# A change to a kernel

A Trainium2 kernel in Tile. Each change is traced through the code before it is run; then its result is given, and at the end why.

## The inputs

From the reference program:

~~~python
D_MODEL = 1024
BATCH = 1
SEQ = 512
DEPTH = 1
N_HEADS = 8
HEAD_DIM = 64
N_KV = 2
GQA = N_HEADS // N_KV
CMP_BLOCK = 32
CMP_STRIDE = 16
SLC_BLOCK = 64
N_SLC = 16
WINDOW = 512
Q_BLOCK = 128
SLC_Q_BLOCK = 64
FORCE_SCORE = 1e4
SCALE = 1.0 / math.sqrt(HEAD_DIM)
CONV_WIDTH = D_MODEL
CONV_K = 3
D_FF = 4 * D_MODEL
EPS = 1e-6
NEG_INF = -1e30
QW = N_HEADS * HEAD_DIM
KVW = N_KV * HEAD_DIM
SPLITS = (QW, KVW, KVW, KVW, KVW, KVW, KVW, 3 * N_HEADS,
          CONV_WIDTH, CONV_WIDTH, CONV_WIDTH, D_MODEL, D_MODEL)
PROJ_WIDTH = sum(SPLITS)
SPLIT_POINTS = tuple(int(v) for v in np.cumsum(SPLITS)[:-1])
kernel_name = "hybrid_nsa_shortconv_gated_block"
_drawn_inputs = setup_inputs
def setup_inputs(seed: int = 0) -> dict:
    key = jax.random.key(seed)
    ks = jax.random.split(key, 16)
    nrm = jax.random.normal
    L = DEPTH
    return {
        "x": nrm(ks[0], (BATCH, SEQ, D_MODEL), jnp.float32),
        "norm1_g": 1.0 + 0.1 * nrm(ks[1], (L, D_MODEL), jnp.float32),
        "w_in": nrm(ks[2], (L, D_MODEL, PROJ_WIDTH), jnp.float32) * D_MODEL ** -0.5,
        "q_norm_g": 1.0 + 0.1 * nrm(ks[3], (L, HEAD_DIM), jnp.float32),
        "k_norm_g": 1.0 + 0.1 * nrm(ks[4], (L, 3, HEAD_DIM), jnp.float32),
        "cmp_pos_k": 0.1 * nrm(ks[5], (L, CMP_BLOCK, HEAD_DIM), jnp.float32),
        "cmp_pos_v": 0.1 * nrm(ks[6], (L, CMP_BLOCK, HEAD_DIM), jnp.float32),
        "w_cmp_k": nrm(ks[7], (L, CMP_BLOCK * HEAD_DIM, HEAD_DIM), jnp.float32) * (CMP_BLOCK * HEAD_DIM) ** -0.5,
        "w_cmp_v": nrm(ks[8], (L, CMP_BLOCK * HEAD_DIM, HEAD_DIM), jnp.float32) * (CMP_BLOCK * HEAD_DIM) ** -0.5,
        "conv_w": nrm(ks[9], (L, CONV_K, CONV_WIDTH), jnp.float32) * CONV_K ** -0.5,
        "w_branch_a": nrm(ks[10], (L, QW, D_MODEL), jnp.float32) * QW ** -0.5,
        "w_branch_b": nrm(ks[11], (L, CONV_WIDTH, D_MODEL), jnp.float32) * CONV_WIDTH ** -0.5,
        "w_out": nrm(ks[12], (L, D_MODEL, D_MODEL), jnp.float32) * D_MODEL ** -0.5,
        "norm2_g": 1.0 + 0.1 * nrm(ks[13], (L, D_MODEL), jnp.float32),
        "w_up": nrm(ks[14], (L, D_MODEL, D_FF), jnp.float32) * D_MODEL ** -0.5,
        "w_down": nrm(ks[15], (L, D_FF, D_MODEL), jnp.float32) * D_FF ** -0.5,
    }
def setup_inputs(seed=0):
    import zlib
    import numpy as np
    out = dict(_drawn_inputs(seed))
    spreads = {}
    factors = {'q_norm_g': 3.747, 'k_norm_g': 4.887, 'cmp_pos_k': 8.0}
    for name, (base, spread) in spreads.items():
        noise = np.random.default_rng([zlib.crc32(name.encode()), seed]).standard_normal(out[name].shape)
        drawn = base * np.exp(spread * noise) if base else spread * noise
        out[name] = __import__('jax').numpy.asarray(drawn.astype(out[name].dtype))
    for name, factor in factors.items():
        out[name] = (out[name] * factor).astype(out[name].dtype)
    return out
~~~

## The kernel

This version passes the check below.

~~~python
from contextlib import ExitStack
import concourse.bass as bass
import concourse.tile as tile
from concourse import mybir
F32 = mybir.dt.float32
F32R = mybir.dt.float32r
AF = mybir.ActivationFunctionType
ALU = mybir.AluOpType
AX = mybir.AxisListType
PSUM = bass.MemoryType.PSUM
P = 128
S = 512
DM = 1024
NH = 8
HD = 64
NT = S // P
NKO = DM // P
NFF = 4 * DM // P
EPS = 1e-6
NEG = -1.0e30
WMAX = 1024
Q0, KC0, VC0, KS0, VS0, KW0, VW0, G0 = 0, 512, 640, 768, 896, 1024, 1152, 1280
CB0, CC0, CX0, GA0, GB0 = 1304, 2328, 3352, 4376, 5400
C_POSK, C_POSV, C_GQ, C_GK, C_CW = 0, 16, 32, 33, 36
C_QS, C_SL, C_ID, C_DD, C_DC, C_MK = 60, 68, 76, 204, 716, 844
C_ALL = 972
class Weights:
    def __init__(self, nc, raw, hl, flat, sizes):
        self.nc, self.raw, self.hl, self.flat = nc, raw, hl, flat
        self.sizes = sizes
        self.offs = [0]
        for n in sizes:
            self.offs.append(self.offs[-1] + P * n)
        self.loaded = {}
        self.parts = {}
        self.nl = 0
        self.step = 0
        self.ns = 0
    def load_to(self, i):
        while self.nl <= min(i, len(self.sizes) - 1):
            k, n = self.nl, self.sizes[self.nl]
            t = self.raw.tile([P, WMAX], F32, name="w_raw", tag="w_raw")
            src = self.flat[self.offs[k] : self.offs[k] + P * n].rearrange("(p n) -> p n", p=P)
            self.nc.sync.dma_start(t[:, :n], src)
            self.loaded[k] = t
            self.nl += 1
    def split_step(self):
        nc, k = self.nc, self.ns
        if k >= len(self.sizes):
            return
        n = self.sizes[k]
        if self.step == 0:
            self.load_to(k)
            hi = self.hl.tile([P, WMAX], F32R, name="w_hi", tag="w_hi")
            lo = self.hl.tile([P, WMAX], F32R, name="w_lo", tag="w_lo")
            self.parts[k] = (hi, lo)
        hi, lo = self.parts[k]
        t = self.loaded[k]
        v = slice(0, n // 2) if self.step < 2 else slice(n // 2, n)
        if self.step % 2 == 0:
            nc.scalar.activation(hi[:, v], t[:, v], AF.Copy)
        else:
            nc.vector.tensor_tensor(lo[:, v], t[:, v], hi[:, v].bitcast(F32), ALU.subtract)
        self.step = (self.step + 1) % 4
        if self.step == 0:
            self.loaded.pop(k)
            self.ns += 1
            self.load_to(self.ns + 2)
    def split_to(self, i):
        while self.ns <= min(i, len(self.sizes) - 1):
            self.split_step()
    def get(self, i):
        self.split_to(i)
        return self.parts[i]
def layer(tc, flat, sizes, x, cst, wck, wcv, g1, g2, out):
    nc = tc.nc
    top = ExitStack()
    def pool(name, bufs=1, psum=False, side=None):
        kw = dict(name=name, bufs=bufs, reuse_waits="tile")
        if psum:
            kw["space"] = PSUM
        if side:
            kw["side"] = side
        es = ExitStack()
        p = es.enter_context(tc.tile_pool(**kw))
        return p, es.close
    top.enter_context(tc.manual_schedule())
    cp, close_cp = pool("cp")
    wraw, close_wraw = pool("wraw", 3)
    whl, close_whl = pool("whl", 4)
    xtp, close_xtp = pool("xtp")
    qkv, close_qkv = pool("qkv")
    sp, close_sp = pool("sp", side="right")
    pre, close_pre = pool("pre")
    ps_t, close_ps_t = pool("ps_t", 2, psum=True, side="left")
    ps_tr, close_ps_tr = pool("ps_tr", 2, psum=True, side="left")
    ps_acc, close_ps_acc = pool("ps_acc0", 4, psum=True, side="left")
    W = Weights(nc, wraw, whl, flat, sizes)
    xs = [sp.tile([P, DM], F32, name=f"x{c}") for c in range(NT)]
    g1b = sp.tile([P, DM], F32, name="g1b")
    cs = cp.tile([P, C_ALL], F32, name="cs")
    warm = cp.tile([P, 1], F32, name="warm")
    nc.vector.memset(warm, 1.0)
    nc.scalar.activation(warm, warm, AF.Sqrt)
    def load_x(c):
        nc.sync.dma_start(xs[c], x[c * P : (c + 1) * P, :])
    for b in range(2):
        nc.sync.dma_start(xs[0][:, b * 512 : b * 512 + 512], x[0:P, b * 512 : b * 512 + 512])
    nc.sync.dma_start(g1b, g1.partition_broadcast(P))
    nc.scalar.dma_start(cs[:, C_ID : C_ID + P], cst[:, C_ID : C_ID + P])
    W.load_to(1)
    load_x(1)
    W.load_to(2)
    wck_t = pre.tile([P, 16, HD], F32, name="wck_t")
    wcv_t = pre.tile([P, 16, HD], F32, name="wcv_t")
    ident = cs[:, C_ID : C_ID + P]
    junk = sp.tile([P, DM], F32, name="junk")
    st1 = cp.tile([P, NT], F32, name="st1")
    xh = xtp.tile([P, NKO, S], F32R, name="xh")
    xl = xtp.tile([P, NKO, S], F32R, name="xl")
    def rms_scale(dst, ss, n):
        nc.vector.tensor_scalar(dst, ss, 1.0 / n, EPS, op0=ALU.mult, op1=ALU.add)
        nc.scalar.activation(dst, dst, AF.Sqrt)
        nc.vector.reciprocal(dst, dst)
    def norm_chunk(c):
        ss = st1[:, c : c + 1]
        if c == 0:
            nc.scalar.activation(junk[:, :512], xs[c][:, :512], AF.Square, accum_out=ss)
            nc.vector.tensor_tensor_reduce(
                junk[:, 512:], xs[c][:, 512:], xs[c][:, 512:], 1.0, 0.0,
                op0=ALU.mult, op1=ALU.add, accum_out=warm,
            )
            nc.vector.tensor_tensor(ss, ss, warm, ALU.add)
        else:
            nc.scalar.activation(junk, xs[c], AF.Square, accum_out=ss)
        rms_scale(ss, ss, DM)
        for b in range(2):
            v = slice(b * 512, b * 512 + 512)
            nc.vector.scalar_tensor_tensor(
                xs[c][:, v], xs[c][:, v], ss, g1b[:, v], op0=ALU.mult, op1=ALU.mult
            )
    def transpose_chunk(psp, src, hi, lo, c):
        for kk in range(2):
            pt = psp.tile([P, 4, P], F32, name="ptr", tag="tr")
            for k in range(4):
                ko = 4 * kk + k
                nc.tensor.transpose(pt[:, k, :], src[:, ko * P : (ko + 1) * P], ident)
            h = hi[:, 4 * kk : 4 * kk + 4, c * P : (c + 1) * P]
            nc.scalar.activation(h, pt, AF.Copy)
            nc.vector.tensor_tensor(
                lo[:, 4 * kk : 4 * kk + 4, c * P : (c + 1) * P], pt, h.bitcast(F32), ALU.subtract
            )
    def mm3(ps, a, b, start, stop):
        nc.tensor.matmul(ps, a[0], b[0], start=start, stop=False)
        nc.tensor.matmul(ps, a[0], b[1], start=False, stop=False)
        nc.tensor.matmul(ps, a[1], b[0], start=False, stop=stop)
    q_sb = pre.tile([P, NT, 512], F32, name="q_sb")
    q_ss = cp.tile([P, NT, NH], F32, name="q_ss")
    sq = pre.tile([P, 512], F32, name="sq")
    norm_chunk(0)
    W.split_to(0)
    transpose_chunk(ps_tr, xs[0], xh, xl, 0)
    load_x(2)
    load_x(3)
    nc.sync.dma_start(cs[:, :C_ID], cst[:, :C_ID])
    nc.sync.dma_start(cs[:, C_ID + P :], cst[:, C_ID + P :])
    nc.sync.dma_start(wck_t, wck.rearrange("p (l e) -> p l e", e=HD))
    nc.sync.dma_start(wcv_t, wcv.rearrange("p (l e) -> p l e", e=HD))
    W.split_to(1)
    norm_chunk(1)
    W.split_to(3)
    def xpart(ko, c):
        t = slice(c * P, (c + 1) * P)
        return xh[:, ko, t], xl[:, ko, t]
    for c in range(NT):
        ps = ps_acc.tile([P, 512], F32, name="acc", tag="acc")
        for kp in range(4):
            hi, lo = W.get(kp)
            for k in range(2):
                ko = 2 * kp + k
                w = slice(k * 512, (k + 1) * 512)
                mm3(ps, xpart(ko, c), (hi[:, w], lo[:, w]), ko == 0, ko == NKO - 1)
            if kp == 1 and c + 1 < NT:
                transpose_chunk(ps_tr, xs[c + 1], xh, xl, c + 1)
                if c + 2 < NT:
                    norm_chunk(c + 2)
            if c == NT - 1 and kp < 3:
                W.split_to(4 + kp)
        nc.scalar.activation(q_sb[:, c, :], ps, AF.Copy)
        nc.scalar.activation(sq, ps, AF.Square)
        nc.vector.tensor_reduce(
            q_ss[:, c, :], sq.rearrange("p (h d) -> p h d", d=HD), AX.X, ALU.add
        )
    rms_scale(q_ss, q_ss, HD)
    for c in range(NT):
        v = q_sb[:, c, :].rearrange("p (h d) -> p h d", d=HD)
        (nc.gpsimd if c % 2 else nc.vector).tensor_tensor(
            v, v, q_ss[:, c, :].unsqueeze(2).to_broadcast([P, NH, HD]), ALU.mult
        )
    close_sp()
    zp, close_zp = pool("zp", side="right")
    cvp, close_cvp = pool("cvp", 2, side="right")
    items = []
    pos = [0]
    due = []
    def later(k, fn):
        due.append((pos[0] + k, fn))
    def slot():
        pos[0] += 1
        for d in [d for d in due if d[0] <= pos[0]]:
            due.remove(d)
            d[1]()
        if items and items[0][0] <= pos[0]:
            items.pop(0)[1]()
    def drain():
        while items or due:
            slot()
    def tile_t(ci, rhs, nko, psp, tag="acc"):
        ps = psp.tile([P, S], F32, name="acc", tag=tag)
        tile_t_into(ps, ci, rhs, nko)
        return ps
    def tile_t_into(ps, ci, rhs, nko, n0=0, n1=S, ahead=2):
        hi, lo = W.get(ci)
        for ko in range(nko):
            w = slice(ko * P, (ko + 1) * P)
            mm3(
                ps[:, n0:n1],
                (hi[:, w], lo[:, w]),
                (rhs[0][:, ko, n0:n1], rhs[1][:, ko, n0:n1]),
                ko == 0,
                ko == nko - 1,
            )
            if W.ns <= ci + ahead and ko % 2 == 0:
                W.split_step()
            slot()
        W.split_to(ci + ahead)
    KAB = {}
    for nm in ("ka", "kb", "va", "vb"):
        KAB[nm] = pre.tile([P, 8, 2, 32], F32, name=nm)
        if nm[1] == "b":
            nc.gpsimd.memset(KAB[nm][:, :, :, 31:32], 0.0)
    def cmp_rows(ps, nm, cpos):
        k = 0
        for half, ab in enumerate("ab"):
            dst = KAB[nm + ab]
            n = 32 - half
            for g in range(2):
                for par in range(2):
                    o = slice(par * HD, (par + 1) * HD)
                    src = ps[g * HD : (g + 1) * HD, :].rearrange(
                        "d (c l two) -> d two l c", two=2, l=8
                    )[:, par, :, half:]
                    pp = cs[o, cpos + 8 * half : cpos + 8 * half + 8]
                    k += 1
                    later(k // 2, lambda d=dst[o, :, g, 0:n], src=src, pp=pp, n=n: nc.vector.tensor_tensor(
                        d, src, pp.unsqueeze(2).to_broadcast([HD, 8, n]), ALU.add
                    ))
    ci = 4
    ps = tile_t(ci, (xh, xl), NKO, ps_t)
    ci += 1
    cmp_rows(ps, "k", C_POSK)
    kn = pre.tile([P, NT, 4, 2, HD], F32, name="kn")
    k_ss = cp.tile([P, NT, 4], F32, name="k_ss")
    gates = cp.tile([P, NT, 24], F32, name="gates")
    V = qkv.tile([P, NT, 4, 2, HD], F32R, name="V")
    KS1 = [qkv.tile([P, S], F32R, name=f"KS1_{i}") for i in range(4)]
    KS2 = [qkv.tile([P, S], F32R, name=f"KS2_{i}") for i in range(4)]
    QS = [qkv.tile([P, S], F32R, name=f"QS_{h}") for h in range(NH)]
    gq8 = cp.tile([P, NH], F32, name="gq8")
    nc.vector.tensor_scalar(
        gq8, cs[:, C_QS : C_QS + NH], cs[:, C_GQ : C_GQ + 1], None, op0=ALU.mult
    )
    def q_item(hp):
        pt = ps_tr.tile([P, 4, P], F32, name="ptr", tag="tr")
        for c in range(NT):
            nc.tensor.transpose(pt[:, c, :], q_sb[:, c, hp * P : (hp + 1) * P], ident)
        flat_pt = pt.rearrange("p c t -> p (c t)")
        for e in range(2):
            h = 2 * hp + e
            a, b = slice(e * HD, (e + 1) * HD), slice((1 - e) * HD, (2 - e) * HD)
            sc = gq8[a, h : h + 1]
            nc.scalar.activation(QS[h][a, :], flat_pt[a, :], AF.Copy, scale=sc)
            nc.vector.scalar_tensor_tensor(
                QS[h][b, :], flat_pt[a, :], sc, QS[h][a, :].bitcast(F32),
                op0=ALU.mult, op1=ALU.subtract,
            )
    def k_item(i):
        pt = ps_tr.tile([P, 4, P], F32, name="ptr", tag="tr")
        for c in range(NT):
            nc.tensor.transpose(
                pt[:, c, :], kn[:, c, i, :, :].rearrange("p a d -> p (a d)"), ident
            )
        flat_pt = pt.rearrange("p c t -> p (c t)")
        sc = cs[:, C_GK + 1 + i // 2 : C_GK + 2 + i // 2]
        nc.scalar.activation(KS1[i], flat_pt, AF.Copy, scale=sc)
        nc.vector.scalar_tensor_tensor(
            KS2[i], flat_pt, sc, KS1[i].bitcast(F32), op0=ALU.mult, op1=ALU.subtract
        )
    kcn = cp.tile([64, 2, HD], F32, name="kcn")
    vcn = cp.tile([64, 2, HD], F32R, name="vcn")
    kc_ss = cp.tile([64, 1], F32, name="kc_ss")
    KC = qkv.tile([P, 2, 2, 32], F32R, name="KC")
    VC = qkv.tile([P, 2, 2, HD], F32R, name="VC")
    def compress(ps, nm, w):
        for l in range(16):
            src = KAB[nm + "ab"[l // 8]][:, l % 8, :, :].rearrange("p g c -> p (g c)")
            nc.tensor.matmul(ps, src, w[:, l, :], start=(l == 0), stop=(l == 15))
    def cmp_k():
        ps = ps_tr.tile([P, S], F32, name="ptr", tag="tr")
        compress(ps[:64, :HD], "k", wck_t)
        nc.scalar.activation(kcn[:, 0, :], ps[:64, :HD], AF.Square, accum_out=kc_ss)
        rms_scale(kc_ss, kc_ss, HD)
        for a in range(2):
            nc.vector.tensor_scalar(kcn[:, a, :], ps[:64, :HD], kc_ss, None, op0=ALU.mult)
    def cmp_v():
        ps = ps_tr.tile([P, S], F32, name="ptr", tag="tr")
        compress(ps[:64, :HD], "v", wcv_t)
        nc.scalar.activation(vcn[:, 0, :], ps[:64, :HD], AF.Copy)
        nc.vector.tensor_tensor(
            vcn[:, 1, :], ps[:64, :HD], vcn[:, 0, :].bitcast(F32), ALU.subtract
        )
        for g in range(2):
            for r in range(4):
                dst = VC[32 * r : 32 * r + 32, g, :, :]
                src = vcn[32 * g : 32 * g + 32, :, :].bitcast(F32)
                if r % 2:
                    nc.vector.tensor_copy(dst, src)
                else:
                    nc.scalar.activation(dst, src, AF.Copy)
    def cmp_kt():
        pt = ps_tr.tile([P, 4, P], F32, name="ptr", tag="tr")
        nc.tensor.transpose(pt[:, 0, :64], kcn.rearrange("p a d -> p (a d)"), ident[:64, :64])
        sc = cs[:, C_GK : C_GK + 1]
        src = pt[:, 0, :64].rearrange("p (g c) -> p g c", g=2)
        nc.scalar.activation(KC[:, :, 0, :], src, AF.Copy, scale=sc)
        nc.vector.scalar_tensor_tensor(
            KC[:, :, 1, :], src, sc, KC[:, :, 0, :].bitcast(F32), op0=ALU.mult, op1=ALU.subtract
        )
    def kv_gemm(ci):
        acc = [ps_acc.tile([P, 512], F32, name="acc", tag="acc") for _ in range(NT)]
        for kp in range(4):
            hi, lo = W.get(ci + kp)
            W.split_to(ci + kp + 2)
            for k in range(2):
                ko = 2 * kp + k
                w = slice(k * 268, (k + 1) * 268)
                for c in range(NT):
                    mm3(acc[c][:, :268], xpart(ko, c), (hi[:, w], lo[:, w]), ko == 0, ko == NKO - 1)
                slot()
        return acc
    p0 = pos[0]
    for hp in range(4):
        items.append((p0 + 1 + 2 * hp, lambda hp=hp: q_item(hp)))
    items.append((p0 + 11, cmp_k))
    items.append((p0 + 23, cmp_kt))
    acc = kv_gemm(ci)
    ci += 4
    for c in range(NT):
        kraw = acc[c][:, :256].rearrange("p (b d) -> p b d", d=HD)
        nc.scalar.activation(sq[:, :256], acc[c][:, :256], AF.Square)
        nc.scalar.activation(kn[:, c, :, 0, :], kraw, AF.Copy)
        nc.scalar.activation(gates[:, c, 0:12], acc[c][:, 256:268], AF.Copy)
        nc.vector.tensor_reduce(
            k_ss[:, c, :], sq[:, :256].rearrange("p (b d) -> p b d", d=HD), AX.X, ALU.add
        )
    rms_scale(k_ss, k_ss, HD)
    for c in range(NT):
        r = k_ss[:, c, :].unsqueeze(2).to_broadcast([P, 4, HD])
        nc.vector.tensor_tensor(kn[:, c, :, 1, :], kn[:, c, :, 0, :], r, ALU.mult)
        nc.gpsimd.tensor_tensor(kn[:, c, :, 0, :], kn[:, c, :, 0, :], r, ALU.mult)
    ps = tile_t(ci, (xh, xl), NKO, ps_t)
    ci += 1
    cmp_rows(ps, "v", C_POSV)
    kt = items.pop()
    for i in range(4):
        items.append((p0 + 16 + 2 * i, lambda i=i: k_item(i)))
    items.append(kt)
    items.append((p0 + 24, cmp_v))
    acc = kv_gemm(ci)
    ci += 4
    for c in range(NT):
        vraw = acc[c][:, :256].rearrange("p (b d) -> p b d", d=HD)
        nc.scalar.activation(gates[:, c, 12:24], acc[c][:, 256:268], AF.Copy)
        nc.scalar.activation(V[:, c, :, 0, :], vraw, AF.Copy)
        nc.vector.tensor_tensor(
            V[:, c, :, 1, :], vraw, V[:, c, :, 0, :].bitcast(F32), ALU.subtract
        )
    drain()
    close_ps_acc()
    close_pre()
    ps_sc, close_ps_sc = pool("ps_sc", 3, psum=True, side="left")
    ps_pv, close_ps_pv = pool("ps_pv", 1, psum=True, side="left")
    ap, close_ap = pool("att")
    pcs = [ap.tile([P, NH, 32], F32, name=f"pc{c}") for c in range(NT)]
    pct = [[ap.tile([P, S], F32R, name=f"pct{g}{i}") for i in range(2)] for g in range(2)]
    pbuf = [
        [ap.tile([P, P * (c + 1)], F32, name=f"p{b}_{c}") for c in range(NT)] for b in range(2)
    ]
    ptb = [[ap.tile([P, 1408], F32R, name=f"pt{b}{i}") for i in range(2)] for b in range(2)]
    for t in ptb[0] + ptb[1]:
        nc.gpsimd.memset(t[:, 0:P].bitcast(F32), 0.0)
    nc.scalar.activation(gates, gates, AF.Exp, scale=-1.0)
    nc.vector.tensor_scalar(gates, gates, 1.0, None, op0=ALU.add)
    nc.vector.reciprocal(gates, gates)
    cst_s = cp.tile([P, NT, NH], F32, name="cst_s")
    def cmp_scores(c):
        t = slice(c * P, (c + 1) * P)
        ps = ps_sc.tile([P, NH, 2, 32], F32, name="scc", tag="sc")
        for h in range(NH):
            g = h // 4
            nc.tensor.matmul(
                ps[:, h, :, :], QS[h][:, t], KC[:, g, :, :].rearrange("p a c -> p (a c)"),
                start=True, stop=True,
            )
        pc = pcs[c]
        s = cst_s[:, c, :]
        dc = cs[:, C_DC + 32 * c : C_DC + 32 * c + 32].unsqueeze(1).to_broadcast([P, NH, 32])
        mk = cs[:, C_MK + 32 * c : C_MK + 32 * c + 32].unsqueeze(1).to_broadcast([P, NH, 32])
        sl = cs[:, C_SL : C_SL + NH].unsqueeze(2).to_broadcast([P, NH, 32])
        sb = s.unsqueeze(2).to_broadcast([P, NH, 32])
        nc.vector.tensor_tensor(pc, ps[:, :, 0, :], dc, ALU.add)
        nc.vector.tensor_tensor(pc, ps[:, :, 1, :], pc, ALU.add)
        nc.vector.tensor_reduce(s, pc, AX.X, ALU.max)
        nc.gpsimd.tensor_tensor(pc, pc, sb, ALU.subtract)
        nc.gpsimd.tensor_tensor(pc, pc, sl, ALU.mult)
        def second():
            nc.scalar.activation(pc, pc, AF.Exp)
            nc.gpsimd.tensor_tensor(pc, pc, mk, ALU.mult)
        def third():
            nc.vector.tensor_reduce(s, pc, AX.X, ALU.add)
            nc.vector.tensor_scalar(s, s, 1.0e-30, None, op0=ALU.max)
            nc.vector.reciprocal(s, s)
            nc.vector.tensor_tensor(s, s, gates[:, c, 0:NH], ALU.mult)
            nc.gpsimd.tensor_tensor(pc, pc, sb, ALU.mult)
        later(3, second)
        later(6, third)
    def cmp_pt(g):
        pt = ps_tr.tile([P, 4, P], F32, name="ptr", tag="tr")
        for c in range(NT):
            nc.tensor.transpose(
                pt[:, c, :], pcs[c][:, 4 * g : 4 * g + 4, :].rearrange("p r c -> p (r c)"), ident
            )
        flat_pt = pt.rearrange("p c t -> p (c t)")
        hi, lo = pct[g]
        nc.scalar.activation(hi, flat_pt, AF.Copy)
        nc.vector.tensor_tensor(lo, flat_pt, hi.bitcast(F32), ALU.subtract)
    units = [(h, br) for h in range(NH) for br in range(2)]
    nst = cp.tile([P, 2, 2, NT], F32, name="nst")
    oT = zp.tile([P, 4, S], F32, name="oT")
    pv_now = [None]
    def u_scores(u, c):
        h, br = units[u]
        i = br * 2 + h // 4
        p = pbuf[u % 2]
        mn, sm = nst[:, u % 2, 0, :], nst[:, u % 2, 1, :]
        n = P * (c + 1)
        nn = max(n, 256)
        t = slice(c * P, (c + 1) * P)
        ps = ps_sc.tile([P, S], F32, name="sc", tag="sc")
        nc.tensor.matmul(ps[:, :nn], QS[h][:, t], KS1[i][:, :nn], start=True, stop=False)
        nc.tensor.matmul(ps[:, :nn], QS[h][:, t], KS2[i][:, :nn], start=False, stop=True)
        dd = cs[:, C_DD + S - n : C_DD + S]
        nc.vector.tensor_tensor_reduce(
            p[c], ps[:, :n], dd, -(2.0 ** -(h + 1)), 3.0e38,
            op0=ALU.add, op1=ALU.min, accum_out=mn[:, c : c + 1],
        )
        def expo():
            nc.scalar.activation(
                p[c], p[c], AF.Exp, scale=-1.0, bias=mn[:, c : c + 1], accum_out=sm[:, c : c + 1]
            )
        def norm():
            r = sm[:, c : c + 2]
            nc.vector.tensor_scalar(r, r, 1.0e-30, None, op0=ALU.max)
            nc.vector.reciprocal(r, r)
            nc.vector.tensor_tensor(r, r, gates[:, c : c + 2, (br + 1) * NH + h], ALU.mult)
            for k in (c + 1, c):
                nc.gpsimd.tensor_scalar(
                    p[k], p[k], sm[:, k : k + 1], 1.0, op0=ALU.mult, op1=ALU.mult
                )
        later(1, expo)
        if c % 2 == 0:
            later(3, norm)
    PT_AT = {3: 128, 2: 256, 1: 512, 0: 896}
    def u_trans(u, grp):
        p = pbuf[u % 2]
        pth, ptl = ptb[u % 2]
        pt = ps_tr.tile([P, S], F32, name="ptu", tag="tr")
        n = 0
        for j in grp:
            for c in range(j, NT):
                nc.tensor.transpose(pt[:, n : n + P], p[c][:, j * P : (j + 1) * P], ident)
                n += P
        at = slice(PT_AT[grp[0]], PT_AT[grp[0]] + n)
        nc.scalar.activation(pth[:, at], pt[:, :n], AF.Copy)
        later(1, lambda: nc.vector.tensor_tensor(
            ptl[:, at], pt[:, :n], pth[:, at].bitcast(F32), ALU.subtract
        ))
    def u_pv(u, js):
        h, br = units[u]
        g = h // 4
        pth, ptl = ptb[u % 2]
        if br == 0 and js[0] == 0:
            pv_now[0] = ps_pv.tile([P, S], F32, name="pv", tag="pv")
        pv = pv_now[0]
        for j in js:
            at, q0 = (0, 256) if j == 3 else (PT_AT[j], j * P)
            w = S - q0
            v = V[:, j, br * 2 + g, :, :].rearrange("p a d -> p (a d)")
            nc.tensor.matmul(
                pv[:, q0:], v, pth[:, at : at + w], start=(br == 0 and j == 0), stop=False
            )
            nc.tensor.matmul(
                pv[:HD, q0:], v[:, :HD], ptl[:, at : at + w], start=False, stop=False
            )
    def u_fin(u):
        h = units[u][0]
        g, r = h // 4, h % 4
        pv = pv_now[0]
        rr = slice(32 * r, 32 * r + 32)
        v = VC[rr, g, :, :].rearrange("p a d -> p (a d)")
        chi, clo = pct[g]
        nc.tensor.matmul(pv[:HD, :], v[:, :HD], clo[rr, :], start=False, stop=False)
        nc.tensor.matmul(pv, v, chi[rr, :], start=False, stop=True)
        up = cvp.tile([HD, S], F32, name="pv_up", tag="pv_up", bufs=1)
        nc.scalar.activation(up, pv[HD:, :], AF.Copy)
        nc.vector.tensor_tensor(
            oT[(h % 2) * HD : (h % 2 + 1) * HD, h // 2, :], pv[:HD, :], up, ALU.add
        )
    nu = len(units)
    seq = []
    for u in range(nu + 2):
        s = [lambda c=c, u=u: u_scores(u, c) for c in (3, 2, 1, 0)] if u < nu else []
        t, f = [], []
        if 1 <= u <= nu:
            t = [lambda g=g, v=u - 1: u_trans(v, g) for g in ((3, 2), (1,), (0,))]
        if u >= 2:
            f = [lambda j=j, v=u - 2: u_pv(v, j) for j in ((0, 1), (2, 3))]
            if units[u - 2][1]:
                f.append(lambda v=u - 2: u_fin(v))
        for k in range(4):
            seq += s[k : k + 1]
            if k:
                seq += t[k - 1 : k]
            if u < 2 and k % 2:
                seq.append(lambda c=2 * u + k // 2: cmp_scores(c))
        seq += f[:2]
        if u == 3:
            seq += [lambda g=g: cmp_pt(g) for g in range(2)]
        seq += f[2:]
    step = (3 * NKO * NKO - 14) / len(seq)
    items.extend((pos[0] + 5 + int(i * step), x) for i, x in enumerate(seq))
    z = zp.tile([P, NKO, S], F32, name="z")
    us = [cvp.tile([P, S + 2], F32, name=f"u{b}", bufs=1) for b in range(2)]
    for u in us:
        nc.gpsimd.memset(u[:, 0:2], 0.0)
    for j in range(NKO):
        u = us[j % 2]
        cw = [cs[:, C_CW + 3 * j + k : C_CW + 3 * j + k + 1] for k in range(3)]
        c_sb = cvp.tile([P, S], F32, name="c_sb", tag="c_sb", bufs=1)
        y = cvp.tile([P, S], F32, name="y", tag="y", bufs=1)
        ps_c = tile_t(ci, (xh, xl), NKO, ps_t)
        later(1, lambda c_sb=c_sb, ps=ps_c: nc.scalar.activation(c_sb, ps, AF.Copy))
        ps_x = tile_t(ci + 1, (xh, xl), NKO, ps_t)
        def conv_u(u=u, y=y, c_sb=c_sb, ps=ps_x, cw=cw):
            nc.vector.tensor_tensor(u[:, 2:], ps, c_sb, ALU.mult)
            nc.gpsimd.tensor_scalar(y, u[:, 2:], cw[2], 1.0, op0=ALU.mult, op1=ALU.mult)
        def conv_y(k, u=u, y=y, cw=cw):
            nc.vector.scalar_tensor_tensor(
                y, u[:, k : k + S], cw[k], y, op0=ALU.mult, op1=ALU.add
            )
        later(1, conv_u)
        later(4, lambda f=conv_y: f(1))
        later(6, lambda f=conv_y: f(0))
        ps_b = tile_t(ci + 2, (xh, xl), NKO, ps_t)
        later(1, lambda j=j, y=y, ps=ps_b: nc.vector.tensor_tensor(z[:, j, :], ps, y, ALU.mult))
        ci += 3
    drain()
    for f in (close_ps_pv, close_ps_sc, close_ap, close_cvp, close_qkv):
        f()
    bp, close_bp = pool("bp")
    zh = bp.tile([P, NKO, S], F32R, name="zh")
    zl = bp.tile([P, NKO, S], F32R, name="zl")
    oh = bp.tile([P, 4, S], F32R, name="oh")
    ol = bp.tile([P, 4, S], F32R, name="ol")
    mp, close_mp = pool("mp", side="right")
    mh = mp.tile([P, NKO, S], F32R, name="mh")
    ml = mp.tile([P, NKO, S], F32R, name="ml")
    gp, close_gp = pool("gp", 2)
    def split(hi, lo, src):
        nc.scalar.activation(hi, src, AF.Copy)
        nc.vector.tensor_tensor(lo, src, hi.bitcast(F32), ALU.subtract)
    for n in range(NKO):
        sg = []
        for i in range(2):
            ps = tile_t(ci, (xh, xl), NKO, ps_t)
            s = gp.tile([P, S], F32, name=f"sg{i}", tag=f"sg{i}")
            nc.scalar.activation(s, ps, AF.Sigmoid)
            sg.append(s)
            ci += 1
            if n == 0 and i == 0:
                for k in range(4):
                    split(oh[:, k, :], ol[:, k, :], oT[:, k, :])
            if n == 0 and i == 1:
                for k in range(NKO):
                    split(zh[:, k, :], zl[:, k, :], z[:, k, :])
        ps = tile_t(ci, (oh, ol), 4, ps_t)
        nc.vector.tensor_tensor(sg[0], ps, sg[0], ALU.mult)
        ps = tile_t(ci + 1, (zh, zl), NKO, ps_t)
        nc.vector.tensor_tensor(sg[1], ps, sg[1], ALU.mult)
        nc.vector.tensor_tensor(sg[0], sg[0], sg[1], ALU.add)
        split(mh[:, n, :], ml[:, n, :], sg[0])
        ci += 2
    for f in (close_gp, close_bp, close_xtp):
        f()
    hp_, close_hp = pool("hp")
    hh = hp_.tile([P, NKO, S], F32R, name="hh")
    hl = hp_.tile([P, NKO, S], F32R, name="hl")
    x1 = [hp_.tile([P, DM], F32, name=f"x1_{c}") for c in range(NT)]
    np_, close_np = pool("np")
    g2b = np_.tile([P, DM], F32, name="g2b")
    junk2 = np_.tile([P, 512], F32, name="junk2")
    hn = [np_.tile([P, DM], F32, name=f"hn{b}") for b in range(2)]
    st2 = cp.tile([P, NT, 2], F32, name="st2")
    for c in range(NT):
        nc.scalar.dma_start(x1[c], x[c * P : (c + 1) * P, :])
    nc.scalar.dma_start(g2b, g2.partition_broadcast(P))
    ps_acc, close_ps_acc = pool("ps_acc3", 4, psum=True, side="left")
    def part(t, ko, c):
        s = slice(c * P, (c + 1) * P)
        return t[0][:, ko, s], t[1][:, ko, s]
    def res_add(c, nh, ps):
        v = x1[c][:, nh * 512 : (nh + 1) * 512]
        nc.vector.tensor_tensor(v, ps, v, ALU.add)
        return v
    def tok_gemm(ci, act, koff, after, tok_outer):
        if not tok_outer:
            acc = [ps_acc.tile([P, 512], F32, name="acc", tag="acc") for _ in range(NT)]
            for kp in range(4):
                hi, lo = W.get(ci + kp)
                W.split_to(ci + kp + 2)
                for k in range(2):
                    ko = 2 * kp + k
                    w = slice(k * 512, (k + 1) * 512)
                    for c in range(NT):
                        mm3(acc[c], part(act, koff + ko, c), (hi[:, w], lo[:, w]),
                            ko == 0, ko == NKO - 1)
                        if ko == NKO - 1:
                            after(c, acc[c])
        else:
            for c in range(NT):
                ps = ps_acc.tile([P, 512], F32, name="acc", tag="acc")
                for kp in range(4):
                    hi, lo = W.get(ci + kp)
                    for k in range(2):
                        ko = 2 * kp + k
                        w = slice(k * 512, (k + 1) * 512)
                        mm3(ps, part(act, koff + ko, c), (hi[:, w], lo[:, w]),
                            ko == 0, ko == NKO - 1)
                    if c == NT - 1:
                        W.split_to(ci + 4 + kp)
                after(c, ps)
    def o_first(c, ps):
        v = res_add(c, 0, ps)
        nc.scalar.activation(junk2, v, AF.Square, accum_out=st2[:, c, 0:1])
    def o_second(c, ps):
        v = res_add(c, 1, ps)
        nc.scalar.activation(junk2, v, AF.Square, accum_out=st2[:, c, 1:2])
        r = st2[:, c, 0:1]
        nc.vector.tensor_tensor(r, r, st2[:, c, 1:2], ALU.add)
        rms_scale(r, r, DM)
        nc.vector.scalar_tensor_tensor(hn[c % 2], x1[c], r, g2b, op0=ALU.mult, op1=ALU.mult)
        if c > 0:
            transpose_chunk(ps_tr, hn[(c - 1) % 2], hh, hl, c - 1)
    tok_gemm(ci, (mh, ml), 0, o_first, False)
    tok_gemm(ci + 4, (mh, ml), 0, o_second, True)
    ci += 8
    close_mp()
    close_zp()
    up, close_up = pool("up", 2)
    rp, close_rp = pool("rp", 2)
    def new_act():
        return (
            up.tile([P, NKO, S], F32R, name="uh", tag="uh"),
            up.tile([P, NKO, S], F32R, name="ul", tag="ul"),
        )
    def act_evac(ps, act, f):
        r = rp.tile([P, S], F32, name="r", tag="r")
        nc.scalar.activation(r, ps, AF.Relu)
        nc.vector.scalar_tensor_tensor(r, ps, 0.0, r, op0=ALU.max, op1=ALU.mult)
        split(act[0][:, f, :], act[1][:, f, :], r)
    def up_group(ci, act, f0=0):
        for f in range(f0, 8):
            act_evac(tile_t(ci + f, (hh, hl), NKO, ps_t), act, f)
    act = new_act()
    pss = [ps_acc.tile([P, S], F32, name="acc", tag="acc") for _ in range(4)]
    for half in range(2):
        for f in range(4):
            tile_t_into(
                pss[f], ci + f, (hh, hl), NKO, n0=256 * half, n1=256 * half + 256, ahead=0
            )
            if half:
                W.split_to(ci + 4 + f)
                act_evac(pss[f], act, f)
        if half == 0:
            transpose_chunk(ps_tr, hn[(NT - 1) % 2], hh, hl, NT - 1)
    up_group(ci, act, 4)
    ci += 8
    def add_evac(nh):
        def f(c, ps):
            res_add(c, nh, ps)
        return f
    def out_evac(nh):
        def f(c, ps):
            v = res_add(c, nh, ps)
            nc.sync.dma_start(out[c * P : (c + 1) * P, nh * 512 : (nh + 1) * 512], v)
        return f
    for g in range(4):
        nxt = None
        if g < 3:
            nxt = new_act()
            up_group(ci, nxt)
            ci += 8
        for nh in range(2):
            last = g == 3
            tok_gemm(ci, act, 0, (out_evac if last else add_evac)(nh), last and nh == 1)
            ci += 4
        act = nxt
    for f in (close_rp, close_up, close_np, close_hp, close_ps_acc, close_ps_tr, close_ps_t, close_whl, close_wraw, close_cp):
        f()
    top.close()
def _chunks(w_in, w_a, w_b, w_out, w_up, w_down):
    import numpy as np
    out = []
    def add(m):
        k, n = m.shape
        out.append(np.ascontiguousarray(m.reshape(k // P, P, n).transpose(1, 0, 2)).reshape(P, -1))
    def cols(w, c0, n=P):
        return w[:, c0 : c0 + n]
    for kp in range(4):
        add(w_in[256 * kp : 256 * kp + 256, Q0 : Q0 + 512])
    for c0, a, b, g in ((KC0, KS0, KW0, G0), (VC0, VS0, VW0, G0 + 12)):
        add(cols(w_in, c0))
        m = np.concatenate([cols(w_in, a), cols(w_in, b), cols(w_in, g, 12)], axis=1)
        for kp in range(4):
            add(m[256 * kp : 256 * kp + 256])
    for j in range(NKO):
        for c0 in (CC0, CX0, CB0):
            add(cols(w_in, c0 + j * P))
    for n in range(NKO):
        add(cols(w_in, GA0 + n * P))
        add(cols(w_in, GB0 + n * P))
        add(cols(w_a, n * P))
        add(cols(w_b, n * P))
    for nh in range(2):
        for kp in range(4):
            add(w_out[256 * kp : 256 * kp + 256, 512 * nh : 512 * nh + 512])
    def up(g):
        for f in range(8):
            add(cols(w_up, (8 * g + f) * P))
    def down(g):
        for nh in range(2):
            for kp in range(4):
                r0 = g * DM + 256 * kp
                add(w_down[r0 : r0 + 256, 512 * nh : 512 * nh + 512])
    up(0)
    for g in range(4):
        if g < 3:
            up(g + 1)
        down(g)
    sizes = [a.shape[1] for a in out]
    return np.concatenate([a.reshape(-1) for a in out]), sizes
def _constants():
    import numpy as np
    f = np.float32
    h = np.arange(NH)
    qs = np.broadcast_to(2.0 ** (h - 2.0), (P, NH)).astype(f)
    sl = np.broadcast_to(2.0 ** -(h + 1.0), (P, NH)).astype(f)
    p = np.arange(P)[:, None]
    c = np.arange(S)[None, :]
    dist = p - (c - 384)
    dd = np.where(dist >= 0, -dist, NEG).astype(f)
    t = np.arange(NT)[None, :, None] * P + np.arange(P)[:, None, None]
    cb = np.arange(32)[None, None, :]
    dist = t - (cb * 16 + 31)
    ok = (dist >= 0) & (cb < 31)
    dc = np.where(ok, -dist, NEG).astype(f).reshape(P, -1)
    mk = ok.astype(f).reshape(P, -1)
    return qs, sl, np.eye(P, dtype=f), dd, dc, mk
def kernel(**inputs):
    import numpy as np
    import concourse.bacc as bacc
    from concourse.bass_utils import run_bass_kernel_spmd
    a = {k: np.asarray(v) for k, v in inputs.items()}
    flat, sizes = _chunks(
        a["w_in"][0], a["w_branch_a"][0], a["w_branch_b"][0], a["w_out"][0], a["w_up"][0], a["w_down"][0]
    )
    def pos(m):
        return m.reshape(16, 2, HD).transpose(1, 2, 0).reshape(P, 16)
    def wc(m):
        return np.ascontiguousarray(m.reshape(16, P, HD).transpose(1, 0, 2)).reshape(P, 16 * HD)
    gq = np.tile(a["q_norm_g"][0], 2).reshape(P, 1)
    gk = np.tile(a["k_norm_g"][0].T, (2, 1))
    cw = a["conv_w"][0].reshape(3, NKO, P).transpose(2, 1, 0).reshape(P, 24)
    cst = np.concatenate(
        [pos(a["cmp_pos_k"][0]), pos(a["cmp_pos_v"][0]), gq, gk, cw, *_constants()], axis=1
    )
    assert cst.shape == (P, C_ALL)
    arrays = {
        "w_flat": flat,
        "x_in": np.ascontiguousarray(a["x"][0]),
        "cst": np.ascontiguousarray(cst),
        "wck": wc(a["w_cmp_k"][0]),
        "wcv": wc(a["w_cmp_v"][0]),
        "g1": np.ascontiguousarray(a["norm1_g"][0]),
        "g2": np.ascontiguousarray(a["norm2_g"][0]),
    }
    nc = bacc.Bacc("TRN2", target_bir_lowering=False, num_devices=1)
    t = {k: nc.dram_tensor(k, v.shape, F32, kind="ExternalInput").ap() for k, v in arrays.items()}
    out = nc.dram_tensor("y_out", (S, DM), F32, kind="ExternalOutput").ap()
    with tile.TileContext(nc) as tc:
        layer(tc, t["w_flat"], sizes, t["x_in"], t["cst"], t["wck"], t["wcv"], t["g1"], t["g2"], out)
    r = run_bass_kernel_spmd(nc, [arrays], core_ids=[0])
    return r.results[0]["y_out"].reshape(1, S, DM)
~~~

## The check

Each version is built for the chip and then run in the instruction-level simulator with its race detector on. The run must end, and the outputs must be finite and agree with the reference within bounds. A version can fail by a data race, a semaphore race, a deadlock, NaN or inf, wrong values, a read of memory that it has not written, or a refusal by the build. The simulator fills memory that was never written with NaN and refuses most reads of bytes that still belong to an earlier tile. Tile gives a tile its slot at its first write; tiles of one tag take their slots in the order in which the code first writes them, while other ready work may be reordered; a deadlock over slots is found when the kernel is built.

## Change 1, to the kernel above

~~~diff
--- before.py
+++ after.py
@@ -22,8 +22,8 @@
 Q0, KC0, VC0, KS0, VS0, KW0, VW0, G0 = 0, 512, 640, 768, 896, 1024, 1152, 1280
 CB0, CC0, CX0, GA0, GB0 = 1304, 2328, 3352, 4376, 5400
 C_POSK, C_POSV, C_GQ, C_GK, C_CW = 0, 16, 32, 33, 36
-C_QS, C_SL, C_ID, C_DD, C_DC, C_MK = 60, 68, 76, 204, 716, 844
-C_ALL = 972
+C_QS, C_SL, C_ID, C_DD, C_DR, C_DC, C_MK = 60, 68, 76, 204, 716, 1228, 1356
+C_ALL = 1484
 class Weights:
     def __init__(self, nc, raw, hl, flat, sizes):
         self.nc, self.raw, self.hl, self.flat = nc, raw, hl, flat
@@ -263,8 +263,8 @@
     k_ss = cp.tile([P, NT, 4], F32, name="k_ss")
     gates = cp.tile([P, NT, 24], F32, name="gates")
     V = qkv.tile([P, NT, 4, 2, HD], F32R, name="V")
-    KS1 = [qkv.tile([P, S], F32R, name=f"KS1_{i}") for i in range(4)]
-    KS2 = [qkv.tile([P, S], F32R, name=f"KS2_{i}") for i in range(4)]
+    KS1 = [qkv.tile([P, 2 * S], F32R, name=f"KS1_{i}") for i in range(2)]
+    KS2 = [qkv.tile([P, 2 * S], F32R, name=f"KS2_{i}") for i in range(2)]
     QS = [qkv.tile([P, S], F32R, name=f"QS_{h}") for h in range(NH)]
     gq8 = cp.tile([P, NH], F32, name="gq8")
     nc.vector.tensor_scalar(
@@ -285,16 +285,20 @@
                 op0=ALU.mult, op1=ALU.subtract,
             )
     def k_item(i):
+        br, g = i // 2, i % 2
         pt = ps_tr.tile([P, 4, P], F32, name="ptr", tag="tr")
         for c in range(NT):
             nc.tensor.transpose(
-                pt[:, c, :], kn[:, c, i, :, :].rearrange("p a d -> p (a d)"), ident
+                pt[:, c if br else NT - 1 - c, :],
+                kn[:, c, i, :, :].rearrange("p a d -> p (a d)"),
+                ident,
             )
         flat_pt = pt.rearrange("p c t -> p (c t)")
-        sc = cs[:, C_GK + 1 + i // 2 : C_GK + 2 + i // 2]
-        nc.scalar.activation(KS1[i], flat_pt, AF.Copy, scale=sc)
+        sc = cs[:, C_GK + 1 + br : C_GK + 2 + br]
+        k1, k2 = (t[g][:, br * S : (br + 1) * S] for t in (KS1, KS2))
+        nc.scalar.activation(k1, flat_pt, AF.Copy, scale=sc)
         nc.vector.scalar_tensor_tensor(
-            KS2[i], flat_pt, sc, KS1[i].bitcast(F32), op0=ALU.mult, op1=ALU.subtract
+            k2, flat_pt, sc, k1.bitcast(F32), op0=ALU.mult, op1=ALU.subtract
         )
     kcn = cp.tile([64, 2, HD], F32, name="kcn")
     vcn = cp.tile([64, 2, HD], F32R, name="vcn")
@@ -394,8 +398,11 @@
     pcs = [ap.tile([P, NH, 32], F32, name=f"pc{c}") for c in range(NT)]
     pct = [[ap.tile([P, S], F32R, name=f"pct{g}{i}") for i in range(2)] for g in range(2)]
     pbuf = [
-        [ap.tile([P, P * (c + 1)], F32, name=f"p{b}_{c}") for c in range(NT)] for b in range(2)
+        [ap.tile([P, P * (c + 1)], F32, name=f"p{b}_{c}") for c in range(1, NT)] for b in range(2)
     ]
+    p0buf = [ap.tile([P, P], F32, name=f"p0_{b}") for b in range(4)]
+    def p_of(u, c):
+        return pbuf[u % 2][c - 1] if c else p0buf[u % 4]
     ptb = [[ap.tile([P, 1408], F32R, name=f"pt{b}{i}") for i in range(2)] for b in range(2)]
     for t in ptb[0] + ptb[1]:
         nc.gpsimd.memset(t[:, 0:P].bitcast(F32), 0.0)
@@ -445,50 +452,59 @@
         nc.scalar.activation(hi, flat_pt, AF.Copy)
         nc.vector.tensor_tensor(lo, flat_pt, hi.bitcast(F32), ALU.subtract)
     units = [(h, br) for h in range(NH) for br in range(2)]
-    nst = cp.tile([P, 2, 2, NT], F32, name="nst")
+    nst = cp.tile([P, 4, 2, NT], F32, name="nst")
     oT = zp.tile([P, 4, S], F32, name="oT")
     pv_now = [None]
     def u_scores(u, c):
         h, br = units[u]
-        i = br * 2 + h // 4
-        p = pbuf[u % 2]
-        mn, sm = nst[:, u % 2, 0, :], nst[:, u % 2, 1, :]
         n = P * (c + 1)
-        nn = max(n, 256)
+        a, b = (S - n, S + P) if c == 0 else (S, S + n) if br else (S - n, S)
         t = slice(c * P, (c + 1) * P)
         ps = ps_sc.tile([P, S], F32, name="sc", tag="sc")
-        nc.tensor.matmul(ps[:, :nn], QS[h][:, t], KS1[i][:, :nn], start=True, stop=False)
-        nc.tensor.matmul(ps[:, :nn], QS[h][:, t], KS2[i][:, :nn], start=False, stop=True)
-        dd = cs[:, C_DD + S - n : C_DD + S]
-        nc.vector.tensor_tensor_reduce(
-            p[c], ps[:, :n], dd, -(2.0 ** -(h + 1)), 3.0e38,
-            op0=ALU.add, op1=ALU.min, accum_out=mn[:, c : c + 1],
-        )
-        def expo():
-            nc.scalar.activation(
-                p[c], p[c], AF.Exp, scale=-1.0, bias=mn[:, c : c + 1], accum_out=sm[:, c : c + 1]
-            )
-        def norm():
-            r = sm[:, c : c + 2]
+        for k, ks in enumerate((KS1, KS2)):
+            nc.tensor.matmul(
+                ps[:, : b - a], QS[h][:, t], ks[h // 4][:, a:b], start=k == 0, stop=k == 1
+            )
+        def soft(v, src):
+            p = p_of(v, c)
+            mn, sm = (nst[:, v % 4, k, c : c + 1] for k in range(2))
+            dd = C_DD + S - n if c == 0 or units[v][1] else C_DR
+            nc.vector.tensor_tensor_reduce(
+                p, src, cs[:, dd : dd + n], -(2.0 ** -(h + 1)), 3.0e38,
+                op0=ALU.add, op1=ALU.min, accum_out=mn,
+            )
+            later(1, lambda: nc.scalar.activation(
+                p, p, AF.Exp, scale=-1.0, bias=mn, accum_out=sm
+            ))
+        if c == 0:
+            for k in range(2):
+                soft(u + k, ps[:, k * P : (k + 1) * P])
+        else:
+            soft(u, ps[:, :n])
+        def norm(c0):
+            r = nst[:, u % 4, 1, c0 : c0 + 2]
             nc.vector.tensor_scalar(r, r, 1.0e-30, None, op0=ALU.max)
             nc.vector.reciprocal(r, r)
-            nc.vector.tensor_tensor(r, r, gates[:, c : c + 2, (br + 1) * NH + h], ALU.mult)
-            for k in (c + 1, c):
+            nc.vector.tensor_tensor(r, r, gates[:, c0 : c0 + 2, (br + 1) * NH + h], ALU.mult)
+            for k in (c0 + 1, c0):
                 nc.gpsimd.tensor_scalar(
-                    p[k], p[k], sm[:, k : k + 1], 1.0, op0=ALU.mult, op1=ALU.mult
+                    p_of(u, k), p_of(u, k), nst[:, u % 4, 1, k : k + 1], 1.0,
+                    op0=ALU.mult, op1=ALU.mult,
                 )
-        later(1, expo)
-        if c % 2 == 0:
-            later(3, norm)
+        if c == 2 or c == br:
+            later(3, lambda: norm(2 if c == 2 else 0))
     PT_AT = {3: 128, 2: 256, 1: 512, 0: 896}
     def u_trans(u, grp):
-        p = pbuf[u % 2]
+        br = units[u][1]
         pth, ptl = ptb[u % 2]
         pt = ps_tr.tile([P, S], F32, name="ptu", tag="tr")
         n = 0
         for j in grp:
             for c in range(j, NT):
-                nc.tensor.transpose(pt[:, n : n + P], p[c][:, j * P : (j + 1) * P], ident)
+                k = j if br else c - j
+                nc.tensor.transpose(
+                    pt[:, n : n + P], p_of(u, c)[:, k * P : (k + 1) * P], ident
+                )
                 n += P
         at = slice(PT_AT[grp[0]], PT_AT[grp[0]] + n)
         nc.scalar.activation(pth[:, at], pt[:, :n], AF.Copy)
@@ -529,7 +545,7 @@
     nu = len(units)
     seq = []
     for u in range(nu + 2):
-        s = [lambda c=c, u=u: u_scores(u, c) for c in (3, 2, 1, 0)] if u < nu else []
+        s = [lambda c=c, u=u: u_scores(u, c) for c in (3, 2, 1, 0)[: 4 - u % 2]] if u < nu else []
         t, f = [], []
         if 1 <= u <= nu:
             t = [lambda g=g, v=u - 1: u_trans(v, g) for g in ((3, 2), (1,), (0,))]
@@ -556,13 +572,12 @@
     for j in range(NKO):
         u = us[j % 2]
         cw = [cs[:, C_CW + 3 * j + k : C_CW + 3 * j + k + 1] for k in range(3)]
-        c_sb = cvp.tile([P, S], F32, name="c_sb", tag="c_sb", bufs=1)
         y = cvp.tile([P, S], F32, name="y", tag="y", bufs=1)
         ps_c = tile_t(ci, (xh, xl), NKO, ps_t)
-        later(1, lambda c_sb=c_sb, ps=ps_c: nc.scalar.activation(c_sb, ps, AF.Copy))
+        later(1, lambda y=y, ps=ps_c: nc.scalar.activation(y, ps, AF.Copy))
         ps_x = tile_t(ci + 1, (xh, xl), NKO, ps_t)
-        def conv_u(u=u, y=y, c_sb=c_sb, ps=ps_x, cw=cw):
-            nc.vector.tensor_tensor(u[:, 2:], ps, c_sb, ALU.mult)
+        def conv_u(u=u, y=y, ps=ps_x, cw=cw):
+            nc.vector.tensor_tensor(u[:, 2:], ps, y, ALU.mult)
             nc.gpsimd.tensor_scalar(y, u[:, 2:], cw[2], 1.0, op0=ALU.mult, op1=ALU.mult)
         def conv_y(k, u=u, y=y, cw=cw):
             nc.vector.scalar_tensor_tensor(
@@ -628,11 +643,11 @@
     def part(t, ko, c):
         s = slice(c * P, (c + 1) * P)
         return t[0][:, ko, s], t[1][:, ko, s]
-    def res_add(c, nh, ps):
-        v = x1[c][:, nh * 512 : (nh + 1) * 512]
+    def res_add(c, nh, ps, o=0, n=512):
+        v = x1[c][:, nh * 512 + o : nh * 512 + o + n]
         nc.vector.tensor_tensor(v, ps, v, ALU.add)
         return v
-    def tok_gemm(ci, act, koff, after, tok_outer):
+    def tok_gemm(ci, act, after, tok_outer, last=False):
         if not tok_outer:
             acc = [ps_acc.tile([P, 512], F32, name="acc", tag="acc") for _ in range(NT)]
             for kp in range(4):
@@ -642,23 +657,29 @@
                     ko = 2 * kp + k
                     w = slice(k * 512, (k + 1) * 512)
                     for c in range(NT):
-                        mm3(acc[c], part(act, koff + ko, c), (hi[:, w], lo[:, w]),
+                        mm3(acc[c], part(act, ko, c), (hi[:, w], lo[:, w]),
                             ko == 0, ko == NKO - 1)
                         if ko == NKO - 1:
                             after(c, acc[c])
         else:
             for c in range(NT):
-                ps = ps_acc.tile([P, 512], F32, name="acc", tag="acc")
-                for kp in range(4):
-                    hi, lo = W.get(ci + kp)
-                    for k in range(2):
-                        ko = 2 * kp + k
-                        w = slice(k * 512, (k + 1) * 512)
-                        mm3(ps, part(act, koff + ko, c), (hi[:, w], lo[:, w]),
-                            ko == 0, ko == NKO - 1)
-                    if c == NT - 1:
-                        W.split_to(ci + 4 + kp)
-                after(c, ps)
+                parts = 2 if last and c == NT - 1 else 1
+                for b in range(parts):
+                    n = 512 // parts
+                    ps = ps_acc.tile([P, 512], F32, name="acc", tag="acc")
+                    for kp in range(4):
+                        hi, lo = W.get(ci + kp)
+                        for k in range(2):
+                            ko = 2 * kp + k
+                            w = slice(k * 512 + b * n, k * 512 + (b + 1) * n)
+                            mm3(ps[:, :n], part(act, ko, c), (hi[:, w], lo[:, w]),
+                                ko == 0, ko == NKO - 1)
+                        if c == NT - 1:
+                            W.split_to(ci + 4 + kp)
+                    if parts == 1:
+                        after(c, ps)
+                    else:
+                        after(c, ps[:, :n], b * n, n)
     def o_first(c, ps):
         v = res_add(c, 0, ps)
         nc.scalar.activation(junk2, v, AF.Square, accum_out=st2[:, c, 0:1])
@@ -671,8 +692,8 @@
         nc.vector.scalar_tensor_tensor(hn[c % 2], x1[c], r, g2b, op0=ALU.mult, op1=ALU.mult)
         if c > 0:
             transpose_chunk(ps_tr, hn[(c - 1) % 2], hh, hl, c - 1)
-    tok_gemm(ci, (mh, ml), 0, o_first, False)
-    tok_gemm(ci + 4, (mh, ml), 0, o_second, True)
+    tok_gemm(ci, (mh, ml), o_first, False)
+    tok_gemm(ci + 4, (mh, ml), o_second, True)
     ci += 8
     close_mp()
     close_zp()
@@ -710,9 +731,10 @@
             res_add(c, nh, ps)
         return f
     def out_evac(nh):
-        def f(c, ps):
-            v = res_add(c, nh, ps)
-            nc.sync.dma_start(out[c * P : (c + 1) * P, nh * 512 : (nh + 1) * 512], v)
+        def f(c, ps, o=0, n=512):
+            v = res_add(c, nh, ps, o, n)
+            o += nh * 512
+            nc.sync.dma_start(out[c * P : (c + 1) * P, o : o + n], v)
         return f
     for g in range(4):
         nxt = None
@@ -722,7 +744,9 @@
             ci += 8
         for nh in range(2):
             last = g == 3
-            tok_gemm(ci, act, 0, (out_evac if last else add_evac)(nh), last and nh == 1)
+            tok_gemm(
+                ci, act, (out_evac if last else add_evac)(nh), last and nh == 1, last and nh == 1
+            )
             ci += 4
         act = nxt
     for f in (close_rp, close_up, close_np, close_hp, close_ps_acc, close_ps_tr, close_ps_t, close_whl, close_wraw, close_cp):
@@ -779,13 +803,15 @@
     c = np.arange(S)[None, :]
     dist = p - (c - 384)
     dd = np.where(dist >= 0, -dist, NEG).astype(f)
+    dist = p - c % P + c // P * P
+    dr = np.where(dist >= 0, -dist, NEG).astype(f)
     t = np.arange(NT)[None, :, None] * P + np.arange(P)[:, None, None]
     cb = np.arange(32)[None, None, :]
     dist = t - (cb * 16 + 31)
     ok = (dist >= 0) & (cb < 31)
     dc = np.where(ok, -dist, NEG).astype(f).reshape(P, -1)
     mk = ok.astype(f).reshape(P, -1)
-    return qs, sl, np.eye(P, dtype=f), dd, dc, mk
+    return qs, sl, np.eye(P, dtype=f), dd, dr, dc, mk
 def kernel(**inputs):
     import numpy as np
     import concourse.bacc as bacc
~~~

### Trace

1. The hunks in order.
- Constants: `C_DR` = 716 with 512 columns, `C_DC` = 1228, `C_MK` = 1356, `C_ALL` = 1484; `cs` grows.
- `KS1`, `KS2`: two tiles of [128, 1024] each, indexed by group, in place of four of [128, 512].
- `k_item`: branch 0 chunks go to `pt` reversed; output to column half `br`.
- `pbuf` loses chunk 0; four `p0buf` tiles; `p_of`.
- `nst` gets 4 slots; `u_scores` scores chunk 0 of both branches at once; `norm` trigger changes.
- `u_trans`: block index `k`.
- `seq`: odd units skip c = 0.
- Convolution: `c_sb` removed, `y` takes the copy.
- `res_add`, `tok_gemm`, `out_evac`: last chunk split in two halves of 256, tag "acc".
- `_constants`: `dr`.

2. Constants. 204+512 = 716, +512 = 1228, +128 = 1356, +128 = 1484, in the order `dd, dr, dc, mk`. `dma_start(cs[:, C_ID + P :], ...)` loads all of it.

3. Space. Per partition: `cs` +2048 bytes, `qkv` unchanged (4×4096 against 8×2048), pool "att" +1024 (four p0 tiles against two), `cvp` −2048, `nst` +64. -style figures: Net in the attention phase is about +1088; the phases without `cvp` carry +2112. Is any phase near 208 KiB? Attention: wraw 12, whl 32, xtp 32, qkv 16+16+8+1.5, zp 24, cvp about 8, att 4+8+9+2+22, cp about 7: about 201.5 KiB. Early q phase: 12+32+32+41.5, sp 24, pre 8+8+2+8+8 = 34, cp 7: about 183. Down phase: 12+32+7, qkv closed, hp 48, np 14, up 64, rp 4: 181. W_out phase: 51+48+14+24+32 = 169. The tightest is more than 5 KiB under the usable ≈208 KiB that the Trainium skill's "SBUF — State Buffer" gives.

4. Key layout. `kn[:, c, i]`: i = 0,1 are KS groups, i = 2,3 KW groups, so `br, g = i // 2, i % 2` matches the old `i = br * 2 + h // 4`. Columns 0..511 hold branch 0 chunks in order 3,2,1,0; columns 512..1023 hold branch 1 chunks 0..3. All four `k_item` calls write both halves of both groups before `drain()`. `k1` is F32R written by ScalarE, `k2` by VectorE, each with one PSUM input `flat_pt`.

5. Score ranges. c = 0 (even u only): a = 384, b = 640, which is branch 0 chunk 0 then branch 1 chunk 0; same h for u and u+1. Width 256. `soft(u, ps[:, 0:128])`, `soft(u+1, ps[:, 128:256])`, both with `dd = C_DD + 384`, the diagonal mask. Branch 0, c = 2: n = 384, columns 128..511, chunks 2,1,0. Column j of the range lies in chunk c − j//128, so the distance is p − j%128 + 128·(j//128), which is `dr`. Block 0 is the diagonal, masked where p < j%128. Branch 1, c = 3: columns 512..1023 with `C_DD + 0`; c = 1: 512..767 with `C_DD + 256`, distance p − j + 128, right for query chunk 1. Widths are 256, 384, 512, within a bank. `start=k == 0` opens each group.

6. Transposes of p. For branch 0, key chunk j of query chunk c sits at block c − j: c = 3, j = 3 gives 0; c = 3, j = 0 gives 3; c = 0, j = 0 gives 0 in `p0buf`. All lie inside width 128(c+1). Branch 1 keeps k = j. `u_pv` sees the same layout as before.

7. Timing of deferred work. Count `seq`: scores 8×4+8×3 = 56, t 48, pv 32, fin 8, cmp 4+2: 150. step = 178/150 ≈ 1.187, so items fall 1 or 2 slots apart; `slot()` runs due work before the item. The last item is at pos+5+176 = 181, within 192 slots.

8. Does any `norm` precede its exp, or any transpose precede its `norm`? Even u ≥ 2: s3, s2, t(3,2), s1, t(1), s0, t(0), f, f, fin. Odd u: s3, s2, t(3,2), s1, t(1), t(0), f, f.
- norm(2) comes 3 slots after s2; the exps for c = 3 and 2 came 1 slot after their scores. Its first reader is t(3,2) in the next round, at least 6 items on.
- Even u, `c == br` = 0: norm(0) 3 slots after s0; exps of c = 1 and c = 0 are done. p[1] is first read by t(1), five items into the next round.
- Odd u, `c == br` = 1: norm(0) 3 slots after s1; sm column 0 of slot u%4 came from `soft(u + k)` in round u−1, sm column 1 one slot after s1. Reader t(1) is in round u+1, nine items on.
- u = 0: s3, s2, cmp0, s1, s0, cmp1; u = 1: s3, s2, cmp2, t(3,2) of unit 0. norm(2) of unit 0 fell far earlier; norm(0) falls 3 slots after s0, and t(1) is seven items after s0.
c = 2 never equals br, so each unit gets exactly two `norm` calls.

9. Buffer reuse. In even round u, s0 writes `p0buf[u%4]` and `p0buf[(u+1)%4]`, and the following t(0) of unit u−1 reads `p0buf[(u−1)%4]`: three distinct tiles. With u = 2: writes 2 and 3, reads 1. With u = 4: writes 0 and 1; unit 0 was read in round 1, unit 1 in round 2. `nst` slots follow the same u%4; unit u−3's norm is long issued. `pbuf[u%2]` is rewritten in round u+2, after t(0) of round u+1. Last trip: u = 14 writes slots 2, 3; unit 15 is read in round 16. The closures `p`, `mn`, `sm` are local to each `soft` call.

10. PSUM pool `ps_sc`, 3 slots. Both reads of the c = 0 bank are VectorE instructions issued at once after the matmuls; the exp reads SBUF only. No second engine reads that bank.

11. Convolution with `y`, `bufs=1`. Relative slots for j: ps_c 1–8, copy into `y` at 9, ps_x ends 16, `conv_u` at 17, `conv_y` at 20 and 22, ps_b ends 24, the `z` multiply reading `y` at 25. The next `y` is first written at 33, after its predecessor's last read, so the single slot frees without a cycle. In `conv_u` VectorE reads `y`, then GpSimd overwrites it while reading `u[:, 2:]`, which that same VectorE instruction wrote; Tile records both the read-after-write on `u` and the write-after-read on `y`. The values equal those through `c_sb`. The removed tile takes only its own waits along.

12. Last GEMM. `last` holds only for g = 3, nh = 1, with `out_evac`. c = 3: b = 0 uses weight columns k·512+0..255, b = 1 uses +256..511, separate "acc" tiles, each opened at ko = 0. `res_add` slices 512+o; the DMA writes columns 512..767 and 768..1023. `W.split_to(ci + 4 + kp)` is capped at the last chunk, already split, so the four `whl` slots stay valid for b = 1. Five "acc" tiles share four slots; the fifth waits on c = 0's add, issued earlier. For `o_second`, parts = 1, and the sequence is as before.

13. Weighing. No step found a fault. The riskiest new access is unit u+1's chunk 0 written a round early into `p0buf` and `nst`, closed by `p0buf[u % 4]` and `nst[:, v % 4, ...]` with four slots. Next is SBUF space in attention, estimated about 6 KiB under the limit, with pool placement not shown. The version is expected to pass.

Verdict before the run: it passes the check (chance of passing: 85 in 100).

### Result

The version deadlocked.

~~~text
DeadlockException: Deadlock detected!
Tile w_raw_1105 (needed by I-1106, InstDMACopy from kernel.py::44) is waiting for a slot of tag 'w_raw' (without tag= or offset=, a tile's tag is its name) of pool 'wraw' (bufs=3); all of that tag's slots are held by w_raw_802, w_raw_841, w_raw_996.
Tile p0_1_936 (needed by I-1038, InstCustomDveAnt from kernel.py::472) is waiting for a slot of tag 'p0_1' (without tag= or offset=, a tile's tag is its name) of pool 'att' (bufs=1); all of that tag's slots are held by p0_1_929.
Tile sc_1088 (needed by I-1089, InstMatmult from kernel.py::465) is waiting for a slot of tag 'sc' (without tag= or offset=, a tile's tag is its name) of pool 'ps_sc' (bufs=3); all of that tag's slots are held by sc_1034, sc_1072, scc_1046.
If the tiles on a line above must be live at the same time, raise bufs= for their tag or give some of them another tag.
  line 846, in kernel: with tile.TileContext(nc) as tc:
~~~

## Trying a fix

The second message line is the root: `p0_1_936` wants the one slot of tag `p0_1`, held by `p0_1_929`. A tile without `tag=` or `offset=` takes its name as tag. `pbuf` with b = 0 makes `p0_1`, `p0_2`, `p0_3`, numbers 929 to 931; b = 1 takes 932 to 934. The added `p0buf` line makes `p0_0` to `p0_3` from 935, so 936 is `p0buf[1]`. In round 0 `sc_1034` gets matmuls I-1035 and I-1036, then `soft(0)` is I-1037 and `soft(1)` I-1038. That write waits for `pbuf[0][0]`, which units up to 14 still use. VectorE stops, `sc_1034` stays held by its unfinished reader, and the `sc_1088` and `w_raw_1105` waits are likely consequences. `p0_2` and `p0_3` collide alike. The chunk-0 tiles need names of their own; raising `bufs=` would also enlarge every pool tag.

~~~diff
--- before.py
+++ after.py
@@ -401,5 +401,5 @@
         [ap.tile([P, P * (c + 1)], F32, name=f"p{b}_{c}") for c in range(1, NT)] for b in range(2)
     ]
-    p0buf = [ap.tile([P, P], F32, name=f"p0_{b}") for b in range(4)]
+    p0buf = [ap.tile([P, P], F32, name=f"pfirst{b}") for b in range(4)]
     def p_of(u, c):
         return pbuf[u % 2][c - 1] if c else p0buf[u % 4]
~~~

With names `pfirst0` to `pfirst3`, no two tiles of pool "att" share a tag, so the six `pbuf` and four `p0buf` tiles each get a slot at first write and I-1038 no longer waits. Three formerly merged tags separate, adding 1536 bytes per partition; the attention phase then totals about 202 KiB against about 208. The remaining risk is a later fault that this early stop hid; slot orders of `p0buf`, `nst`, `y` and the last "acc" tiles recount clean. Chance of passing: 90 in 100.

The patched version passed the check.

The pass confirms that, with four distinct `p0buf` names, the build orders every instruction and the simulated outputs agree with the reference; the patched version was not run on a chip. The patch cures the fault and keeps the whole change. It gives up only 1536 bytes per partition. The try's "would also enlarge every pool tag" is false of `bufs=` in `tile()`: `pv_up` sets it for one tag alone.

## Why change 1 failed

The deciding rule comes from the message: without `tag=` or `offset=`, a tile's tag is its name, and equal tags in one pool share that tag's slots, the pool's `bufs` unless `tile()` sets its own `bufs=`. Pool "att" is opened with the default `bufs=1`. Before the change one pattern, `f"p{b}_{c}"` with c = 0..3, named all eight probability tiles, so their names were distinct. Tile finds the cycle while building.

On a chip. The build stops while the instructions are being ordered, so no program exists and nothing reaches a chip.

The trace in hindsight. Step 9 fell short. Its "three distinct tiles" do have three tags among themselves, but it compared only list indices u%4 within `p0buf` and assumed that none of those tiles shares a slot with a `pbuf` tile. Step 1 noted "four `p0buf` tiles" but left pool tags unexamined. Expanding the two f-strings would have shown the repeats.

Step 3's "four p0 tiles against two" rests on the same assumption and holds only for the patched version. Step 8 puts fin in the even rounds, but `if units[u - 2][1]` puts it in the odd rounds from u = 3. So for odd u from 5 to 13 the next round's t(1) is ten items after s1, not nine (eight for u = 1, twelve for u = 3 with its two `cmp_pt` items, seven for u = 15). In round 1, t(3,2) comes before cmp2, not after it; unit 0's t(1) is still seven items after s0, as stated. None of this bears on the failure. Step 13 named the right buffer and closed it with the wrong line.

To carry over. When a change adds tiles named by an f-string without `tag=` or `offset=`, expand every name in that pool and look for repeats; equal names share that tag's slots (the pool's `bufs` unless `tile()` sets its own `bufs=`), and the build deadlocks when more of them must be live at once than there are slots.
